# A change to a kernel

A Trainium2 kernel in Tile. Each change is traced through the code before it is run; then its result is given, and at the end why.

## The inputs

From the reference program:

~~~python
D_MODEL = 1024
BATCH = 1
SEQ = 512
DEPTH = 2
N_MIXERS = 4
HEAD_DIM = 64
ROPE_THETA = 500000.0
ROT_DIM = HEAD_DIM // 4
Q_BLOCK = 128
A_HEADS = 16
A_KV_HEADS = 4
A_WINDOW = 128
B_HEADS = 16
B_Q_RANK = 384
B_KV_RANK = 256
B_NOPE = 64
B_ROPE = 32
B_V = 64
C_HEADS = 16
C_KV_HEADS = 4
C_CMP_LEN = 32
C_CMP_STRIDE = 16
C_CMP_HIDDEN = 128
C_SEL_LEN = 64
C_N_SEL = 16
C_WINDOW = 512
D_HEADS = 8
D_SUB = 64
M_GROUPS = 4
M_PER_GROUP = 8
M_EXPERTS = M_GROUPS * M_PER_GROUP
M_TOPK = 2
M_HIDDEN = 512
LN_EPS = 1e-5
RMS_EPS = 1e-6
D_MIX = D_MODEL
N_GROUPS = 4
GROUP_WIDTH = D_MIX // N_GROUPS
N_HEADS_GROUP = GROUP_WIDTH // HEAD_DIM
CONF_KERNEL = 31
SHORT_KERNEL = 3
FFN_KERNEL = 3
D_FF = 2816
BLOCK_Q = 128
RET_CHUNK = 128
ROPE_BASE = 10000.0
NORM_EPS = 1e-6
N_IN_SLICES = 12
D_IN = N_IN_SLICES * GROUP_WIDTH
_drawn_inputs = setup_inputs
def setup_inputs(seed=0):
    out = dict(first_inputs(seed))
    for name, value in second_inputs(seed + 1).items():
        if name != "x":
            out[name + "_2"] = value
    return out
def setup_inputs(seed=0):
    import zlib
    import numpy as np
    out = dict(_drawn_inputs(seed))
    spreads = {}
    factors = {'b_q_norm': 7.01, 'b_kv_norm': 3.987, 'conf_dw_b_2': 2.848, 'conf_ln_b_2': 5.999}
    for name, (base, spread) in spreads.items():
        noise = np.random.default_rng([zlib.crc32(name.encode()), seed]).standard_normal(out[name].shape)
        drawn = base * np.exp(spread * noise) if base else spread * noise
        out[name] = jnp.asarray(drawn.astype(out[name].dtype))
    for name, factor in factors.items():
        out[name] = (out[name] * factor).astype(out[name].dtype)
    return out
~~~

## The kernel

This version passes the check below. Parts that the changes do not touch are left out, as marked.

~~~python
import math
from contextlib import ExitStack
import numpy as np
import concourse.bass as bass
import concourse.tile as tile
from concourse import mybir
from concourse.bass import ds
F32 = mybir.dt.float32
F32R = mybir.dt.float32r
BF16 = mybir.dt.bfloat16
I32 = mybir.dt.int32
AF = mybir.ActivationFunctionType
ALU = mybir.AluOpType
AX = mybir.AxisListType.X
PSUM = bass.MemoryType.PSUM
T = 512
D = 1024
NT = 4
BIG = 1.0e30
LOW = -3.0e38
ALPHA = (2 * 2) ** 0.25
LN_EPS = 1e-5
RMS_EPS = 1e-6
NE = 32
CAP = 64
NB = 34
NWT = 17
OVERFLOW = True
FF = 2816
# ... lines 30 to 33 left out
    def rope_table(inv):
        ang = (pos[:, None] * inv[None, :].astype(f)).astype(f).astype(np.float64)
        cos, sin = np.cos(ang).astype(f), np.sin(ang).astype(f)
        t = np.stack([np.concatenate([cos, cos], 1), np.concatenate([-sin, sin], 1)], 1)
        n = t.shape[2]
        return np.ascontiguousarray(t.reshape(NT, 128, 2, n).transpose(1, 0, 2, 3).reshape(128, NT * 2 * n))
    def inv_rope(rot):
        half = rot // 2
        return (f(1.0) / np.power(f(500000.0), np.arange(half, dtype=f) * f(2.0 / rot), dtype=f)).astype(f)
# ... lines 43 to 70 left out
    def __init__(self, b, n):
        self.tiles = []
        self.grow(b, n)
    def grow(self, b, n):
        for i in range(0, n, 2):
            if n - i >= 2:
                self.tiles.append((b.bt([128, 2, T], F32R, "xh"), b.bt([128, 2, T], F32R, "xl")))
            else:
                t = b.bt([128, 2, T], F32R, "xhl")
                self.tiles.append((t[:, 0:1], t[:, 1:2]))
    def pair(self, k):
        return self.tiles[k // 2]
    def __getitem__(self, k):
        h, l = self.tiles[k // 2]
        return h[:, k % 2], l[:, k % 2]
class Build:
    def __init__(self, tc, I, out, ctx):
        self.tc, self.nc, self.I, self.out = tc, tc.nc, I, out
        nc = self.nc
        pool = lambda n, **k: ctx.enter_context(tc.tile_pool(name=n, bufs=1, **k))
        self.cst = pool("cst")
        self.bigp = pool("bigp")
        self.wtp = pool("wtp")
        self.smp = pool("smp")
# ... lines 95 to 97 left out
        self.live = self.stream = self.n = 0
        self.queue, self.ready, self.taken = [], [], []
        self.h = [self.cst.tile([128, D], F32, name=f"h{c}") for c in range(NT)]
        self.mhalf = self.cst.tile([128, 1], F32, name="mhalf")
# ... lines 102 to 105 left out
    def late_consts(self):
        for n, w in (("ones", 128), ("iota", CAP), ("desc", 8), ("upper", 128), ("blk", 128), ("blk2", 2)):
            setattr(self, n, self.const("t_" + n, [128, w]))
        self.ident16 = self.cst.tile([128, 128], BF16, name="ident16")
        self.nc.vector.tensor_copy(self.ident16, self.ident)
    def const(self, name, shape):
        t = self.cst.tile(shape, F32, name=name)
        self.nc.sync.dma_start(t, self.I[name])
        return t
    def nm(self, p):
        self.n += 1
        return f"{p}{self.n}"
    def bt(self, shape, dt=F32, name="b"):
        self.live += 1
        assert self.live <= NB, "big slots"
        return self.bigp.tile(shape, dt, name=self.nm(name), tag="big", bufs=NB)
    def free(self, n=1):
        self.live -= n
        assert self.live >= 0
        self.pump()
    def wt(self, shape, dt=F32, name="w"):
        return self.wtp.tile(shape, dt, name=self.nm(name), tag="wt", bufs=NWT)
    def sm(self, cols, name="s"):
        if cols <= 16:
            return self.smp.tile([128, cols], F32, name=self.nm(name), tag="sm", bufs=40)
        return self.smp.tile([128, cols], F32, name=self.nm(name), tag="sml", bufs=8)
    def ps(self, shape, name="p", dt=F32):
        return self.psp.tile(shape, dt, name=self.nm(name), tag="ps", bufs=8)
    def push(self, specs, cap):
        self.queue.extend((sp, cap) for sp in specs)
        self.pump()
    def recap(self, cap):
        self.queue = [(sp, cap) for sp, _ in self.queue]
        self.pump()
    def pump(self):
        while self.queue:
            (parts, shape, split), cap = self.queue[0]
            cost = 2 if split else 1
            if self.live + cost + split > NB or self.stream + cost > cap:
                return
            self.queue.pop(0)
            self.live += cost
            self.stream += cost
            self.ready.append((self.load(parts, shape, split), cost))
    def load(self, parts, shape, split):
        nc = self.nc
        st = self.bigp.tile(shape, F32, name=self.nm("st"), tag="big", bufs=NB)
# ... lines 153 to 156 left out
        hi = self.bigp.tile(shape, F32R, name=self.nm("hi"), tag="big", bufs=NB)
        lo = self.bigp.tile(shape, F32R, name=self.nm("lo"), tag="big", bufs=NB)
# ... lines 159 to 164 left out
    def take(self):
        assert self.ready, (self.live, self.stream)
        t, cost = self.ready.pop(0)
        self.taken.append(cost)
        return t
    def done(self):
        n = sum(self.taken)
        self.taken = []
        self.stream -= n
        self.free(n)
    def spec(self, ap, k0, nk, c0, n):
        src = ap[k0 * 128:(k0 + nk) * 128, c0:c0 + n].rearrange("(k p) c -> p k c", p=128)
        return ([(lambda t: t, src)], [128, nk, n], True)
    def spec_tm(self, ap, c0, n=512, ks=None):
        ks = list(range(ap.shape[0] // 128)) if ks is None else ks
        return [self.spec(ap, ks[i], min(2, len(ks) - i), c0, n) for i in range(0, len(ks), 2)]
    def mm3(self, p, ah, al, bh, bl, first, last):
        nc = self.nc
        nc.tensor.matmul(p, ah, bh, start=first, stop=False)
        nc.tensor.matmul(p, ah, bl, start=False, stop=False)
        nc.tensor.matmul(p, al, bh, start=False, stop=last)
# ... lines 186 to 219 left out
    def fm(self, xT, consume):
        hi, lo = self.take()
        p = self.ps([128, T])
        for k in range(8):
            self.mm3(p, hi[:, k], lo[:, k], xT[k][0], xT[k][1], k == 0, k == 7)
        self.done()
        consume(p)
    def split_to(self, hi, lo, src):
        self.nc.scalar.activation(hi, src, AF.Copy)
        self.nc.vector.tensor_tensor(out=lo, in0=src, in1=hi.bitcast(F32), op=ALU.subtract)
    def rstd(self, var, eps, out=None):
        nc = self.nc
        n = var.shape[1]
        r = self.sm(n)
        nc.gpsimd.tensor_scalar(r, var, eps, None, op0=ALU.add)
        nc.gpsimd.tensor_tensor(r, r, self.mhalf.to_broadcast([128, n]), op=ALU.pow)
        return r
    def brow(self, *vs):
        t = self.bt([128, D], F32, "gb")
        n = 0
        for v in vs:
            w = v.shape[-1]
            self.nc.sync.dma_start(t[:, n:n + w], v.rearrange("(o d) -> o d", o=1).broadcast_to([128, w]))
            n += w
        return t
    def ln_chunk(self, c, gb):
        nc = self.nc
        h = self.h[c]
        st = self.sm(12)
        for j in range(2):
            nc.vector.bn_stats(st[:, 6 * j:6 * j + 6], h[:, 512 * j:512 * j + 512])
        mv = self.sm(2)
        nc.vector.bn_aggr(mv, st)
        r = self.rstd(mv[:, 1:2], LN_EPS)
        nc.vector.scalar_tensor_tensor(h, h, mv[:, 0:1], gb[0], op0=ALU.subtract, op1=ALU.mult)
        nc.vector.scalar_tensor_tensor(h, h, r, gb[1], op0=ALU.mult, op1=ALU.add)
# ... lines 256 to 268 left out
    def later(self, c, fn):
        self.tq.append((c, fn))
    def flush(self, upto=NT):
        while self.tq and self.tq[0][0] <= upto:
            self.tq.pop(0)[1]()
    def rope(self, x, tab, nh, half):
        nc = self.nc
        n = nh * half * 2
        tmp = self.sm(n) if n <= 128 else self.wt([128, n], F32, "rp")
        tmp = tmp.rearrange("p (h d) -> p h d", d=2 * half)
        cos = tab[:, 0:1, :].to_broadcast([128, nh, 2 * half])
        s0 = tab[:, 1:2, 0:half].to_broadcast([128, nh, half])
        s1 = tab[:, 1:2, half:2 * half].to_broadcast([128, nh, half])
        nc.vector.tensor_tensor(out=tmp[:, :, 0:half], in0=x[:, :, half:2 * half], in1=s0, op=ALU.mult)
        nc.vector.tensor_tensor(out=tmp[:, :, half:2 * half], in0=x[:, :, 0:half], in1=s1, op=ALU.mult)
        nc.vector.tensor_tensor(out=x, in0=x, in1=cos, op=ALU.mult)
        nc.vector.tensor_tensor(out=x, in0=x, in1=tmp, op=ALU.add)
    def step(self, n=1):
        for _ in range(n):
            next(self.bg, None)
    def weave(self, *gens):
        gens = list(gens)
        while gens:
            for g in list(gens):
                try:
                    next(g)
                except StopIteration:
                    gens.remove(g)
    def specs_a(self):
        w = self.I["a_w_in"][0]
        s = self.spec_tm(w, 1024) + self.spec_tm(w, 0) + self.spec_tm(w, 512)
        wo = self.I["a_w_o"][0]
        o = []
        for half in range(2):
            for gp in range(2):
                v = wo[gp * 512:(gp + 1) * 512, half * 512:(half + 1) * 512].rearrange("(q f d) c -> q d f c", q=2, f=4)
                for f in (0, 2):
                    o.append(([((lambda t, q=q: t[q * 64:(q + 1) * 64]), v[q][:, f:f + 2]) for q in range(2)], [128, 2, 512], True))
        return s, o
    def layer_a(self):
        nc, I = self.nc, self.I
# ... lines 310 to 313 left out
        self.ident = self.const("t_ident", [128, 128])
        self.push(s[:4], 20)
        rt = self.wt([128, NT, 2, 16], F32, "rt")
        nc.sync.dma_start(rt.rearrange("p a b c -> p (a b c)"), I["t_rope_a"])
# ... lines 318 to 320 left out
        nc.sync.dma_start(sink, I["a_sinks"][0:1].broadcast_to([128, 16]))
        self.push(s[4:], 16)
        self.push(o, 12)
        xT = self.xT = XT(self, 8)
        for c in range(NT):
# ... lines 326 to 328 left out
        def eat(dst, nh):
            def f(t, p):
                d = dst[t // 2][:, t % 2]
                nc.scalar.copy(d, p)
                self.rope(d[:, :nh * 64].rearrange("p (h d) -> p h d", d=64)[:, :, 0:16], rt[:, t], nh, 8)
            return f
        k8 = list(range(8))
        for _ in self.tm_block(xT, k8, eat(kv, 4), lag=0):
            pass
        self.late_consts()
        for _ in self.tm_block(xT, k8, eat(qq[0], 8)):
# ... lines 340 to 348 left out
        def tr_q(q):
            qTs = [self.bt([128, 2, T], F32, "qT") for _ in range(2)]
            qT.extend(qTs[j // 2][:, j % 2] for j in range(4))
            for j in range(4):
                p = self.ps([128, T])
                for t in range(NT):
                    nc.tensor.transpose(p[:, t * 128:(t + 1) * 128], qq[q][t // 2][:, t % 2, j * 128:(j + 1) * 128], self.ident)
                (nc.vector.tensor_copy if j % 2 else nc.scalar.copy)(qT[4 * q + j], p)
# ... lines 357 to 372 left out
    def attn_a(self, q, qT, kT, kv, oT, mask, sink):
# ... lines 374 to 376 left out
        for b in range(NT + 1):
            cur = None
            if b < NT:
# ... lines 380 to 384 left out
                for g in range(2):
                    for i in range(2):
                        pe[g, i] = self.ps([128, 2, 256])
                    for m in range(2):
                        for i in range(2):
                            r = slice(i * 64, (i + 1) * 64)
                            nc.tensor.matmul(pe[g, i][:, m, :wd], qT[4 * q + 2 * g + m][r, bs], kT[2 * q + g][r, kb0:kb0 + wd], start=True, stop=True)
                mx, nm, es, sums = self.sm(8), self.sm(8), self.sm(8), self.sm(8)
                hs = slice(8 * q, 8 * q + 8)
                P = {}
# ... lines 395 to 402 left out
            if prev is not None:
                P0, nkb = prev
                PT = []
# ... lines 406 to 413 left out
            if b < NT:
                nc.vector.scalar_tensor_tensor(nm, mx, scale, sink[:, hs], op0=ALU.mult, op1=ALU.max)
                nc.vector.tensor_tensor(out=es, in0=sink[:, hs], in1=nm, op=ALU.subtract)
                nc.vector.tensor_scalar(nm, nm, -1.0, None, op0=ALU.mult)
                for h in range(8):
                    x = P[h][:, :wd]
                    nc.scalar.activation(x, x, AF.Exp, bias=nm[:, h:h + 1], scale=scale, accum_out=sums[:, h:h + 1])
                nc.scalar.activation(es, es, AF.Exp)
            yield
# ... lines 423 to 442 left out
    def proj_ln(self, oT, gb, side, at, nfree):
        nc = self.nc
        def eat(half):
            def f(t, p):
                hc = self.h[t][:, half * 512:(half + 1) * 512]
                nc.vector.scalar_tensor_tensor(hc, hc, ALPHA, p, op0=ALU.mult, op1=ALU.add)
                if half:
                    self.ln_chunk(t, gb)
                    self.after(t)
            return f
        k8 = list(range(8))
        main = self.tm_block_k(oT, k8, eat(0))
        for i, _ in enumerate(side):
            for _ in range(at.get(i, 0)):
                next(main)
        for _ in main:
            pass
        self.free(nfree)
        self.recap(NB)
        for _ in self.tm_block(oT, k8, eat(1), lag=2):
            pass
        self.free(2)
    def specs_moe(self, l):
        g, u, d = self.I["moe_w_gate"][l], self.I["moe_w_up"][l], self.I["moe_w_down"][l]
        s = []
        for p in range(NE // 2):
            for w in (g, u):
                for k in (0, 2, 4, 6):
                    for e in (2 * p, 2 * p + 1):
                        s.append(([(lambda t: t, w[e].rearrange("(p k) c -> p k c", k=8)[:, k:k + 2])], [128, 2, 512], False))
            for k in range(4):
                for e in (2 * p, 2 * p + 1):
                    s.append(([(lambda t: t, d[e].rearrange("(p k) c -> p k c", k=4)[:, k:k + 1])], [128, 1, 1024], False))
        return s
    def moe_begin(self, l):
        nc, I = self.nc, self.I
        self.hh = [self.bt([128, D], F32R, "hh") for _ in range(NT)]
        self.hl = [self.bt([128, D], F32R, "hl") for _ in range(NT)]
        self.wr = self.rt.tile([128, 8, 36], F32, name=self.nm("wr"), tag="wr")
        nc.sync.dma_start(self.wr[:, :, 0:4], I["moe_w_group"][l].rearrange("(k p) c -> p k c", p=128))
        nc.sync.dma_start(self.wr[:, :, 4:36], I["moe_w_expert"][l].rearrange("(k p) c -> p k c", p=128))
        self.L = self.rt.tile([128, NT, 36], F32, name=self.nm("L"), tag="L")
    def moe_chunk(self, c):
        nc = self.nc
        h = self.h[c]
        xs = []
        for j in range(2):
            p = self.ps([128, 4, 128])
            for k in range(4):
                d0 = (4 * j + k) * 128
                nc.tensor.transpose(p[:, k], h[:, d0:d0 + 128], self.ident)
            x = self.wt([128, 4, 128], F32, "xr")
            (nc.vector.tensor_copy if j else nc.scalar.copy)(x, p)
            xs.append(x)
        pl = self.ps([128, 128])
        for k in range(8):
            nc.tensor.matmul(pl[:36], self.wr[:, k], xs[k // 4][:, k % 4], start=(k == 0), stop=(k == 7))
        lt = self.sm(128)
        nc.vector.tensor_copy(lt[:36], pl[:36])
        p2 = self.ps([128, 36])
        nc.tensor.transpose(p2, lt[:36], self.ident[:36, :36])
        nc.vector.tensor_copy(self.L[:, c], p2)
    def moe_parts(self, c):
        nc = self.nc
        nc.scalar.activation(self.hh[c], self.h[c], AF.Copy)
        nc.gpsimd.tensor_tensor(out=self.hl[c], in0=self.h[c], in1=self.hh[c].bitcast(F32), op=ALU.subtract)
    def rtile(self, shape):
        n = int(np.prod(shape[1:]))
        t = self.rt.tile([128, n], F32, name=self.nm("r"), tag="rs" if n <= 32 else "rb", bufs=8 if n <= 32 else 4)
        if len(shape) == 3:
            return t.rearrange("p (a b) -> p a b", a=shape[1])
        return t.rearrange("p (a b c) -> p a b c", a=shape[1], b=shape[2])
    def first_max(self, out, x, n, shape):
        nc = self.nc
        m = self.sm(NT)
        nc.vector.tensor_reduce(m, x, axis=AX, op=ALU.max)
        nc.vector.tensor_tensor(out=out, in0=x, in1=m[:, :, None].to_broadcast(shape), op=ALU.is_equal)
        nc.vector.tensor_tensor(out=out, in0=out, in1=self.desc[:, None, 0:n].to_broadcast(shape), op=ALU.mult)
        k = self.sm(NT)
        nc.vector.tensor_reduce(k, out, axis=AX, op=ALU.max)
        nc.vector.tensor_tensor(out=out, in0=out, in1=k[:, :, None].to_broadcast(shape), op=ALU.is_equal)
        return m
    def route(self):
        nc = self.nc
        L = self.L
# ... lines 528 to 556 left out
        R = self.rt.tile([128, NT, 32], F32, name=self.nm("R"), tag="R")
# ... lines 558 to 575 left out
        Wt = self.rt.tile([128, NT, 32, 3], BF16, name=self.nm("Wt"), tag="Wt")
# ... lines 577 to 581 left out
    def moe_onehot(self, st):
        nc = self.nc
        P = self.wt([128, NT, 2, CAP], F32R, "P")
        sh = [128, NT, 2, CAP]
        nc.vector.tensor_tensor(out=P, in0=st["R"][:, :, :, None].to_broadcast(sh),
                                in1=self.iota[:, None, None, :].to_broadcast(sh), op=ALU.is_equal)
        P16 = self.wt([128, NT, 2 * CAP], BF16, "P16")
        P = P.rearrange("p c e j -> p c (e j)")
        nc.gpsimd.tensor_copy(P16, P.bitcast(F32))
        st["P"], st["P16"] = P, P16
    def moe_gather(self, st):
# ... lines 593 to 614 left out
        C = self.wt([128, NT, 128], F32R, "C")
        nc.scalar.copy(C, pc)
        st.update(xg=xg, ws=ws, C=C)
    def moe_xT(self, st):
        nc = self.nc
        st["xT"] = []
        for kh in range(2):
            p = self.ps([128, 4, 128])
            for k in range(4):
                nc.tensor.transpose(p[:, k], st["xg"][kh][:, k], self.ident)
            x = self.wt([128, 4, 128], F32, "xT")
            (nc.vector.tensor_copy if kh else nc.scalar.copy)(x, p)
            st["xT"].append(x)
    def moe_in(self, st, take):
        nc = self.nc
        p = self.ps([128, 512])
        for k in range(0, 8, 2):
            we = [take(), take()]
            for kk in (k, k + 1):
                for e in range(2):
                    r = slice(e * 64, (e + 1) * 64)
                    nc.tensor.matmul(p[r], st["xT"][kk // 4][:, kk % 4, r], we[e][:, kk - k], start=(kk == 0), stop=(kk == 7))
            self.done()
        return p
    def moe_gate(self, st, take):
        p = self.moe_in(st, take)
        st["sg"] = self.wt([128, 512], F32, "sg")
        self.nc.scalar.activation(st["sg"], p, AF.Silu)
    def moe_up(self, st, take):
        p = self.moe_in(st, take)
        hid = st["hid"] = self.wt([128, 4, 128], F32, "hid")
        self.nc.vector.tensor_tensor(out=hid.rearrange("s k p -> s p k"), in0=st["sg"].rearrange("s (p k) -> s p k", k=4),
                                     in1=p.rearrange("s (p k) -> s p k", k=4), op=ALU.mult)
    def moe_hT(self, st):
        nc = self.nc
        p = self.ps([128, 4, 128])
        for k in range(4):
            nc.tensor.transpose(p[:, k], st["hid"][:, k], self.ident)
        st["hT"] = self.wt([128, 4, 128], F32, "hT")
        nc.scalar.copy(st["hT"], p)
    def moe_down(self, st, take):
        nc = self.nc
        pd = [self.ps([128, 512]) for _ in range(2)]
        for k in range(4):
            we = [take(), take()]
            for j in range(2):
                for e in range(2):
                    r = slice(e * 64, (e + 1) * 64)
                    nc.tensor.matmul(pd[j][r], st["hT"][:, k, r], we[e][:, 0, j * 512:(j + 1) * 512], start=(k == 0), stop=(k == 3))
            self.done()
        st["y"] = []
        for j in range(2):
            yh, yl = self.wt([128, 512], F32R, "yh"), self.wt([128, 512], F32R, "yl")
            nc.scalar.activation(yh, pd[j], AF.Copy, scale=st["ws"])
            nc.vector.scalar_tensor_tensor(yl, pd[j], st["ws"], yh.bitcast(F32), op0=ALU.mult, op1=ALU.subtract)
            st["y"].append((yh, yl))
    def moe_combine(self, st, first, last=None):
        nc = self.nc
        for i in range(8):
            j, c = (i % 2, i // 2) if last else (i // 4, i % 4)
            yh, yl = st["y"][j]
            py = self.ps([128, 512])
            nc.tensor.matmul(py, st["C"][:, c], yh, start=True, stop=False)
            nc.tensor.matmul(py, st["C"][:, c], yl, start=False, stop=True)
            hc = self.h[c][:, j * 512:(j + 1) * 512]
            nc.vector.scalar_tensor_tensor(hc, hc, ALPHA if first else 1.0, py, op0=ALU.mult, op1=ALU.add)
            if last and j:
                last(c)
    def moe_main(self, l, before, last):
        np_ = NE // 2
        sts = [{"R": self.R[:, :, 2 * p:2 * p + 2], "W": self.Wt[:, :, 2 * p:2 * p + 2]} for p in range(np_)]
        self.moe_onehot(sts[0])
        self.moe_gather(sts[0])
        self.moe_xT(sts[0])
        for p, st in enumerate(sts):
            if p == 2:
                self.moe_combine(sts[p - 1], False)
                if OVERFLOW:
                    self.moe_overflow(l)
                self.recap(26)
            nx = sts[p + 1] if p + 1 < np_ else None
            if nx:
                self.moe_onehot(nx)
            else:
                self.free(8)
                before()
            self.moe_gate(st, self.take)
            if p and p != 2:
                self.moe_combine(sts[p - 1], p == 1)
            self.moe_up(st, self.take)
            if nx:
                self.moe_gather(nx)
            self.moe_hT(st)
            if nx:
                self.moe_xT(nx)
            self.moe_down(st, self.take)
        self.moe_combine(sts[-1], False, last)
    def moe_overflow(self, l):
        nc, tc, I = self.nc, self.tc, self.I
        R = self.rt.tile([128, NT, 32], F32, name=self.nm("Rx"), tag="Rx")
        Wt = self.rt.tile([128, NT, 32, 3], BF16, name=self.nm("Wx"), tag="Wx")
        m = self.sm(1)
        nc.vector.tensor_copy(R, self.R)
        nc.vector.tensor_copy(Wt, self.Wt)
        nc.vector.tensor_reduce(m, R.rearrange("p c e -> p (c e)"), axis=AX, op=ALU.max)
        p = self.ps([128, 128])
        nc.tensor.transpose(p[:1], m, self.ident)
        mi = self.rt.tile([1, 1], I32, name=self.nm("mi"), tag="mi")
        nc.vector.tensor_reduce(mi, p[:1], axis=AX, op=ALU.max)
        most = nc.values_load(mi[0:1, 0:1], min_val=0, max_val=T)
        with tc.If(most > CAP):
            with tc.For_i(0, (T - 1) // CAP, 1):
                nc.vector.tensor_scalar(R, R, float(-CAP), None, op0=ALU.add)
                with tc.For_i(0, NE // 2, 1) as p:
                    def dyn():
                        for w in (I["moe_w_gate"][l], I["moe_w_up"][l]):
                            v = w.rearrange("(a two) (p k) c -> a two p k c", two=2, k=8)
                            for k in (0, 2, 4, 6):
                                for e in range(2):
                                    yield v[ds(p, 1), e, :, k:k + 2], [128, 2, 512]
                        v = I["moe_w_down"][l].rearrange("(a two) (p k) c -> a two p k c", two=2, k=4)
                        for k in range(4):
                            for e in range(2):
                                yield v[ds(p, 1), e, :, k:k + 1], [128, 1, 1024]
                    it = dyn()
                    def take():
                        src, shape = next(it)
                        t = self.bigp.tile(shape, F32, name=self.nm("dy"), tag="big", bufs=NB)
                        nc.sync.dma_start(t, src.rearrange("a p k c -> (a p) k c"))
                        return t
                    st = {"R": R[:, :, 0:2], "W": Wt[:, :, 0:2]}
                    self.moe_onehot(st)
                    self.moe_gather(st)
                    self.moe_xT(st)
                    self.moe_gate(st, take)
                    self.moe_up(st, take)
                    self.moe_hT(st)
                    self.moe_down(st, take)
                    self.moe_combine(st, False)
                    tmp = self.rtile([128, NT, 32])
                    nc.vector.tensor_copy(tmp[:, :, 0:30], R[:, :, 2:32])
                    nc.vector.tensor_copy(tmp[:, :, 30:32], R[:, :, 0:2])
                    nc.vector.tensor_copy(R, tmp)
                    tmp = self.rt.tile([128, NT, 32, 3], BF16, name=self.nm("wx"), tag="wx")
                    nc.vector.tensor_copy(tmp[:, :, 0:30], Wt[:, :, 2:32])
                    nc.vector.tensor_copy(tmp[:, :, 30:32], Wt[:, :, 0:2])
                    nc.vector.tensor_copy(Wt, tmp)
    def specs_b(self):
        I = self.I
        w = I["b_w_down"][0]
        a = self.spec_tm(w, 0) + [self.spec(w, 0, 6, 512, 160), self.spec(w, 6, 2, 512, 160)]
        g = []
        for i in range(4):
            uq = I["b_w_uq"][0]
            g += [self.spec(uq, 0, 2, i * 384, 384), self.spec(uq, 2, 1, i * 384, 384)]
            v = I["b_w_ukv"][0].rearrange("(k p) (h n d) -> p k n h d", p=128, n=2, d=64)
            parts = [((lambda t, k=k, n=n: t[:, k, n]), v[:, k, n, 4 * i:4 * i + 4]) for k in range(2) for n in range(2)]
            g.append((parts, [128, 2, 2, 4, 64], True))
        o = self.spec_tm(I["b_w_o"][0], 0) + self.spec_tm(I["b_w_o"][0], 512)
        return a, g, o
    def layer_b(self):
        nc, I = self.nc, self.I
        mask = self.wt([128, 512], F32, "mask")
        nc.sync.dma_start(mask, I["t_mask_b"])
        rt = self.wt([128, NT, 2, 32], F32, "rt")
        nc.sync.dma_start(rt.rearrange("p a b c -> p (a b c)"), I["t_rope_b"])
        gains = self.brow(I["b_q_norm"][0], I["b_kv_norm"][0])
        wd = [self.take() for _ in range(6)]
        cq, ckv = XT(self, 3), XT(self, 2)
        pkr = self.ps([128, T])
        def w(b, k):
            if b == 0:
                hi, lo = wd[k // 2]
                return hi[:, k % 2], lo[:, k % 2]
            hi, lo = wd[4 + k // 6]
            return hi[:, k % 6], lo[:, k % 6]
        def down(t):
            self.flush(t)
            s = slice(t * 128, (t + 1) * 128)
            c0, c1 = self.wt([128, 512], F32, "c0"), self.wt([128, 256], F32, "c1")
            nc.gpsimd.memset(c1[:, 128:160], 0.0)
            jk = self.wt([128, 512], F32, "jk")
            ss = self.sm(4)
            pp = [self.ps([128, 512]), self.ps([128, 512])[:, :160]]
            for b in (1, 0):
                for k in range(8):
                    xh, xl = self.xT[k]
                    self.mm3(pp[b], xh[:, s], xl[:, s], *w(b, k), k == 0, k == 7)
                if b:
                    nc.scalar.copy(c1[:, :128], pp[1][:, :128])
                    nc.vector.tensor_copy(c1[:, 192:224], pp[1][:, 128:160])
                    nc.scalar.activation(jk[:, 0:128], pp[1][:, 0:128], AF.Square, accum_out=ss[:, 2:3])
                    self.rope(c1[:, 192:224].rearrange("p (h d) -> p h d", h=1), rt[:, t], 1, 16)
                    nc.gpsimd.tensor_copy(c1[:, 160:192], c1[:, 192:224])
            nc.scalar.activation(jk[:, :384], pp[0][:, :384], AF.Square, accum_out=ss[:, 0:1])
            nc.scalar.activation(jk[:, 384:512], pp[0][:, 384:512], AF.Square, accum_out=ss[:, 1:2])
            nc.vector.tensor_copy(c0, pp[0])
            nc.vector.tensor_tensor(out=ss[:, 1:2], in0=ss[:, 1:2], in1=ss[:, 2:3], op=ALU.add)
            nc.vector.tensor_scalar(ss[:, 0:1], ss[:, 0:1], 1.0 / 384, None, op0=ALU.mult)
            nc.vector.tensor_scalar(ss[:, 1:2], ss[:, 1:2], 1.0 / 256, None, op0=ALU.mult)
            r = self.rstd(ss[:, 0:2], RMS_EPS)
            nc.vector.scalar_tensor_tensor(c0[:, :384], c0[:, :384], r[:, 0:1], gains[:, 0:384], op0=ALU.mult, op1=ALU.mult)
            nc.vector.scalar_tensor_tensor(c0[:, 384:512], c0[:, 384:512], r[:, 1:2], gains[:, 384:512], op0=ALU.mult, op1=ALU.mult)
            nc.vector.scalar_tensor_tensor(c1[:, 0:128], c1[:, 0:128], r[:, 1:2], gains[:, 512:640], op0=ALU.mult, op1=ALU.mult)
            def rest():
                nc.tensor.transpose(pkr[:96, s], c1[:, 128:224], self.ident)
                p, p2 = self.ps([128, 4, 128]), self.ps([128, 4, 128])
                for f in range(3):
                    nc.tensor.transpose(p[:, f], c0[:, f * 128:(f + 1) * 128], self.ident)
                nc.tensor.transpose(p2[:, 0], c0[:, 384:512], self.ident)
                nc.tensor.transpose(p2[:, 1], c1[:, 0:128], self.ident)
                for x, k, src in ((cq, 0, p[:, 0:2]), (cq, 2, p[:, 2:3]), (ckv, 0, p2[:, 0:2])):
                    hi, lo = x.pair(k)
                    self.split_to(hi[:, :, s], lo[:, :, s], src)
            return rest
        Q, V, K = {}, {}, {}
        ring = [self.bt([128, 2, T], F32, "kr") for _ in range(2)]
        def q_step(g, t, ws):
            if t == 0:
                Q[g] = [self.bt([128, 2, 2, 192], F32, "q") for _ in range(2)]
                ws += [self.take(), self.take()]
            s = slice(t * 128, (t + 1) * 128)
            p = self.ps([128, 512])[:, :384]
            for k in range(3):
                hi, lo = ws[k // 2]
                self.mm3(p, cq[k][0][:, s], cq[k][1][:, s], hi[:, k % 2], lo[:, k % 2], k == 0, k == 2)
            if t == 3:
                self.done()
            d = Q[g][t // 2][:, t % 2]
            nc.scalar.copy(d.rearrange("p j (x d) -> p j x d", d=64)[:, :, 0:3:2],
                           p.rearrange("p (j e d) -> p j e d", j=2, d=96)[:, :, :, 0:64])
            x = p.rearrange("p (j e d) -> p j e d", j=2, d=96)[:, :, :, 64:96]
            o = d[:, :, 64:128].rearrange("p j (e d) -> p j e d", e=2)
            tmp = self.sm(128).rearrange("p (j e d) -> p j e d", j=2, e=2)
            tab = rt[:, t]
            sh = [128, 2, 2, 16]
            nc.vector.tensor_tensor(out=tmp[:, :, :, 0:16], in0=x[:, :, :, 16:32], in1=tab[:, 1:2, None, 0:16].to_broadcast(sh), op=ALU.mult)
            nc.vector.tensor_tensor(out=tmp[:, :, :, 16:32], in0=x[:, :, :, 0:16], in1=tab[:, 1:2, None, 16:32].to_broadcast(sh), op=ALU.mult)
            nc.vector.tensor_tensor(out=o, in0=x, in1=tab[:, 0:1, None, :].to_broadcast([128, 2, 2, 32]), op=ALU.mult)
            nc.gpsimd.tensor_tensor(out=o, in0=o, in1=tmp, op=ALU.add)
        def k_step(u, ws):
            if u % 2 == 0:
                ws.append(self.take())
            hi, lo = ws[0]
            f = lambda t, k: t[:, k, 0, 2 * (u % 2):2 * (u % 2) + 2].rearrange("p h d -> p (h d)")
            p = self.ps([128, T])
            for k in range(2):
                self.mm3(p, f(hi, k), f(lo, k), ckv[k][0], ckv[k][1], k == 0, k == 1)
            nc.vector.tensor_copy(ring[0][:64, u % 2], p[:64])
            nc.vector.tensor_copy(ring[1][64:, u % 2], p[64:])
        def v_step(g, t, ws):
            hi, lo = ws[0]
            if t == 0:
                V[g] = self.bt([128, NT, 4, 64], F32, "v")
            s = slice(t * 128, (t + 1) * 128)
            f = lambda w, k: w[:, k, 1].rearrange("p h d -> p (h d)")
            p = self.ps([128, 512])[:, :256]
            for k in range(2):
                self.mm3(p, ckv[k][0][:, s], ckv[k][1][:, s], f(hi, k), f(lo, k), k == 0, k == 1)
            if t == 3:
                self.done()
            (nc.scalar.copy if t % 2 else nc.vector.tensor_copy)(V[g][:, t].rearrange("p h d -> p (h d)"), p)
        def group(g):
            ws, wk = [], []
            for t in range(NT):
                q_step(g, t, ws)
                yield
            k_step(2 * g, wk)
            yield
            k_step(2 * g + 1, wk)
            yield
            for t in range(NT):
                v_step(g, t, wk)
                yield
        def fill():
            for g in range(4):
                yield from group(g)
            self.free(5)
# ... lines 893 to 895 left out
        def T_(u):
# ... lines 897 to 905 left out
            if u % 2:
                del Q[u // 2]
                self.free(2)
        def blocks(big, small, i):
            return [big[:, 896:1024], small[:, 256 * i:256 * i + 256], big[:, 512:896], big[:, 0:512]]
        def S_(u):
            small = self.wt([128, 512], F32, "Ps")
# ... lines 913 to 915 left out
            for i in range(2):
                big = self.bt([128, D], F32, "P")
                p2, p3 = self.ps([128, 512]), self.ps([128, 512])
                src = [p2[:, 384:512], p1[:, 256 * i:256 * i + 256], p2[:, 0:384], p3]
                dst = blocks(big, small, i)
                m = 96 + 32 * i
                order = (3, 2, 0, 1) if i else (1, 3, 2, 0)
# ... lines 923 to 933 left out
        def E_(u, mx, rs):
            for i in range(2):
                for b in (3, 2, 0, 1):
                    j = 4 * i + b
                    nc.scalar.activation(P[u][i][b], P[u][i][b], AF.Exp, bias=mx[:, j:j + 1], scale=scale, accum_out=rs[:, j:j + 1])
        def N_(u, rs):
            for i in range(2):
                nc.vector.reciprocal(rs[:, 4 * i:4 * i + 4], rs[:, 4 * i:4 * i + 4])
                for b in (3, 2, 1, 0):
                    x, r = P[u][i][b], rs[:, 4 * i + b:4 * i + b + 1]
                    if b == 3:
                        nc.scalar.activation(x, x, AF.Copy, scale=r)
                    else:
                        nc.vector.tensor_scalar(x, x, r, None, op0=ALU.mult)
        def PT_(u):
            PT[u] = self.transpose_causal(P.pop(u))
            self.free(2)
        def PV_(u):
            po = self.causal_pv(PT.pop(u), lambda kb, i: V[u // 2][:, kb, 2 * (u % 2) + i])
            self.split_to(*oT[u], po)
            if u % 2:
                del V[u // 2]
                self.free(1)
# ... lines 957 to 969 left out
        for _ in range(8):
# ... lines 971 to 976 left out
        for _ in range(4):
# ... lines 978 to 1002 left out
    def colparam(self, ap, n):
        r = ap.shape[0] if len(ap.shape) == 2 else 1
        t = self.rt.tile([128, r, n], F32, name=self.nm("cp"), tag=f"cp{r * n}", bufs=8 if r * n < 8 else 2)
        v = ap.rearrange("r (n p) -> p r n", p=128) if len(ap.shape) == 2 else ap.rearrange("(r n p) -> p r n", r=1, p=128)
        for i in range(r):
            self.nc.sync.dma_start(t[:, i], v[:, i])
        return t if len(ap.shape) == 2 else t[:, 0]
    def spec_fm(self, ap, c0):
        return ([(lambda t: t, ap[:, c0:c0 + 128].rearrange("(k p) c -> p k c", p=128))], [128, 8, 128], True)
    MIX_ORDER = (2, 3, 4, 5, 0, 1, 6, 7)
    def specs_mix(self, l):
        w, wo = self.I["w_in_2"][l], self.I["w_out_2"][l]
        fm = lambda *cs: [self.spec_fm(w, c * 128) for c in cs]
        a = fm(2, 3, 0, 1)
        b = fm(4, 6, 5, 7) + self.spec_tm(w, 1024) + self.spec_tm(w, 1536) + fm(20, 21, 22, 23, 16, 17, 18, 19)
        o = self.spec_tm(wo, 0, ks=self.MIX_ORDER) + self.spec_tm(wo, 512, ks=self.MIX_ORDER)
        return a, b, o
    def pre_norm(self, g, c):
        nc = self.nc
        x = self.bt([128, D], F32, "xn")
        ss = self.sm(1)
        nc.scalar.activation(x, self.h[c], AF.Square, accum_out=ss)
        nc.vector.tensor_scalar(ss, ss, 1.0 / D, None, op0=ALU.mult)
        r = self.rstd(ss, RMS_EPS)
        nc.vector.scalar_tensor_tensor(x, self.h[c], r, g, op0=ALU.mult, op1=ALU.mult)
        def f():
            self.t_chunk([x[:, 0:512], x[:, 512:1024]], c)
            self.free(1)
        return f
    def post_half(self, g, src, c, ss, sg):
        nc = self.nc
        jk = self.wt([128, 512], F32, "jk")
        nc.scalar.activation(jk, src, AF.Square, accum_out=ss[:, 0:1])
        nc.vector.tensor_tensor(out=sg, in0=src, in1=g[:, 0:512], op=ALU.mult)
    def post_norm(self, g, src, c, ss, sg):
        nc = self.nc
        jk = self.wt([128, 512], F32, "jk")
        x = self.wt([128, 512], F32, "pn")
        nc.scalar.activation(jk, src, AF.Square, accum_out=ss[:, 1:2])
        nc.vector.tensor_tensor(out=x, in0=src, in1=g[:, 512:1024], op=ALU.mult)
        nc.vector.tensor_scalar(ss[:, 2:3], ss[:, 0:1], ss[:, 1:2], 1.0 / D, op0=ALU.add, op1=ALU.mult)
        r = self.rstd(ss[:, 2:3], RMS_EPS)
        for s, y in ((slice(0, 512), sg), (slice(512, 1024), x)):
            nc.vector.scalar_tensor_tensor(self.h[c][:, s], y, r, self.h[c][:, s], op0=ALU.mult, op1=ALU.add)
    def fm_split(self, n, consume):
        ws = [self.take() for _ in range(n)]
        pp = [self.ps([128, T]) for _ in range(n)]
        for s in (slice(0, 384), slice(384, 512)):
            self.flush(2 if s.start == 0 else 3)
            xT = self.xT
            for (hi, lo), p in zip(ws, pp):
                for k in range(8):
                    self.mm3(p[:, s], hi[:, k], lo[:, k], xT[k][0][:, s], xT[k][1][:, s], k == 0, k == 7)
        self.done()
        for i, p in enumerate(pp):
            consume(i, p)
    def rope_to(self, dst, src, tab, nh, half):
        nc = self.nc
        n = nh * half * 2
        tmp = self.wt([128, n], F32, "rp").rearrange("p (h d) -> p h d", d=2 * half)
        nc.vector.tensor_tensor(out=tmp[:, :, 0:half], in0=src[:, :, half:2 * half], in1=tab[:, 1:2, 0:half].to_broadcast([128, nh, half]), op=ALU.mult)
        nc.vector.tensor_tensor(out=tmp[:, :, half:2 * half], in0=src[:, :, 0:half], in1=tab[:, 1:2, half:2 * half].to_broadcast([128, nh, half]), op=ALU.mult)
        nc.vector.tensor_tensor(out=dst, in0=src, in1=tab[:, 0:1, :].to_broadcast([128, nh, 2 * half]), op=ALU.mult)
        nc.gpsimd.tensor_tensor(out=dst, in0=dst, in1=tmp, op=ALU.add)
    def mix(self, l):
        nc, I = self.nc, self.I
# ... lines 1069 to 1080 left out
        mT.tiles = [None] * 4
        def put(k, hi_src, lo_eng=None):
            if mT.tiles[k // 2] is None:
                mT.tiles[k // 2] = (self.bt([128, 2, T], F32R, "mh"), self.bt([128, 2, T], F32R, "ml"))
            hi, lo = mT[k]
            nc.scalar.activation(hi, hi_src, AF.Copy)
            (lo_eng or nc.vector).tensor_tensor(out=lo, in0=hi_src, in1=hi.bitcast(F32), op=ALU.subtract)
        acc, cin = [], []
        def eat_c(i, p):
            if i < 2:
                x = self.wt([128, T], F32, "ci")
                nc.scalar.activation(x, p, AF.Tanh, scale=0.5)
                cin.append(x)
            else:
                x = cin[i - 2]
                nc.vector.scalar_tensor_tensor(x, x, 1.0, p, op0=ALU.add, op1=ALU.mult)
        def taps():
            for m in range(2):
                a, x = self.wt([128, T], F32, "acc"), cin[m]
                acc.append(a)
                nc.vector.tensor_scalar(a, x, conv[:, 30, m:m + 1], convb[:, m:m + 1], op0=ALU.mult, op1=ALU.add)
                yield
                for s in range(1, 31):
                    nc.vector.scalar_tensor_tensor(a[:, s:], x[:, :T - s], conv[:, 30 - s, m:m + 1], a[:, s:], op0=ALU.mult, op1=ALU.add)
                    yield
# ... lines 1106 to 1113 left out
        def sb(j):
# ... lines 1115 to 1118 left out
            for b in (3, 2, 0, 1):
                for i in range(2):
                    r = slice(i * 64, (i + 1) * 64)
                    nc.tensor.matmul(src[i][b], qT[r, b * 128:(b + 1) * 128], kT[r, :(b + 1) * 128], start=True, stop=True)
            part = lambda big, small, i: [big[:, 896:1024], small[:, i], big[:, 512:896], big[:, 0:512]]
            z, u, m = [], [], []
            for i in range(2):
# ... lines 1126 to 1157 left out
            PT = self.transpose_causal(z)
# ... lines 1159 to 1162 left out
        def eat_v(v, rt_):
            def f(t, p):
                o = 0 if v is vs else 256
                nc.scalar.copy(v[:, t], p[:, o:o + 256])
                d4 = lambda x: x.rearrange("p (h d) -> p h d", d=64)
                self.rope_to(d4(rt_[:, t]), d4(p[:, 256 - o:512 - o]), rot[:, t], 4, 32)
                self.step(5)
            return f
        def eat_s(d, scale):
            def f(p):
                nc.scalar.activation(d, p, AF.Copy, scale=scale)
                self.step(5)
            return f
        S = [sb(0), sb(1)]
# ... lines 1177 to 1208 left out
        def tr_r(j):
            for b in range(2):
                p = self.ps([128, T])
                for t in range(NT):
                    nc.tensor.transpose(p[:, t * 128:(t + 1) * 128], rqt[b][:, t, j * 128:(j + 1) * 128], self.ident)
                (nc.vector.tensor_copy if b else nc.scalar.copy)(rqk[j][:, b], p)
        var = self.ps([128, NT, 2, 2])
        oc = []
        def ret(j):
# ... lines 1218 to 1225 left out
            S = []
            for i in range(2):
                big = self.bt([128, D], F32, "S")
                S.append([big[:, 0:512], big[:, 512:896], small[:, i], big[:, 896:1024]])
            for b in range(NT):
                for i in range(2):
# ... lines 1232 to 1264 left out
        def sc_c(p):
            c = self.wt([128, T], F32, "c")
            nc.scalar.copy(c, p)
            cs.append(c)
        def sc_h(p):
            m = len(ys)
            c = cs[m]
            nc.vector.tensor_tensor(out=c, in0=c, in1=p, op=ALU.mult)
            y = self.wt([128, T], F32, "y")
            nc.vector.tensor_scalar(y, c, scw[:, 2, m:m + 1], None, op0=ALU.mult)
            for s in (1, 2):
                nc.vector.scalar_tensor_tensor(y[:, s:], c[:, :T - s], scw[:, 2 - s, m:m + 1], y[:, s:], op0=ALU.mult, op1=ALU.add)
            ys.append(y)
        def r_g(p):
            sg = self.wt([128, T], F32, "rsg")
            nc.scalar.activation(sg, p, AF.Silu)
            sgs.append(sg)
        def sc_b(m):
            def f(p):
                nc.vector.tensor_tensor(out=ys[m], in0=ys[m], in1=p, op=ALU.mult)
                put(6 + m, ys[m])
            return f
# ... lines 1287 to 1314 left out
        R = [ret(0), ret(1)]
# ... lines 1316 to 1348 left out
        self.gp = self.brow(self.pre) if self.pre is not None else None
        sg, sss = [], []
        def eat0(t, p):
            if t % 2 == 0 and parts is None:
                b = self.bt([128, 2, 512], F32, "sg")
                sg.extend((b[:, 0], b[:, 1]))
            ss = self.sm(3)
            sss.append(ss)
            if parts is not None:
                x = parts[t][:, 0:512]
                nc.vector.tensor_tensor(out=x, in0=x, in1=p, op=ALU.add)
                sg.append(x)
                p = x
            self.post_half(gpost, p, t, ss, sg[t])
        def eat1(t, p):
            if parts is not None:
                x = parts[t][:, 512:1024]
                nc.vector.tensor_tensor(out=x, in0=x, in1=p, op=ALU.add)
                p = x
            self.post_norm(gpost, p, t, sss[t], sg[t])
            self.after(t)
        for _ in self.tm_block_k(xT, order, eat0):
            pass
        for _ in self.tm_block(xT, order, eat1, lag=2):
            pass
        self.free(3 if parts is None else 1)
    def transpose_causal(self, P):
        nc = self.nc
        PT = [[None] * 4, [None] * 4]
        both = None
        for i in range(2):
            for kbs in ((0,), (1, 3), (2,)):
                if kbs == (2,) and i:
                    p, x, o = both
                else:
                    p, x, o = self.ps([128, 512]), self.wt([128, 512], F32, "PT"), 0
                for kb in kbs:
                    n = (NT - kb) * 128
                    for b in range(kb, NT):
                        nc.tensor.transpose(p[:, o + (b - kb) * 128:o + (b - kb + 1) * 128], P[i][b][:, kb * 128:(kb + 1) * 128], self.ident)
                    PT[i][kb] = x[:, o:o + n]
                    o += n
                if kbs == (2,) and i == 0:
                    both = p, x, o
                    continue
                (nc.scalar.copy if (kbs[0] + i) % 2 else nc.vector.tensor_copy)(x[:, :o], p[:, :o])
        return PT
    def causal_pv(self, PT, v):
        po = self.ps([128, T])
        for kb in range(NT):
            for i in range(2):
                self.nc.tensor.matmul(po[i * 64:(i + 1) * 64, kb * 128:], v(kb, i), PT[i][kb], start=(kb == 0), stop=(kb == NT - 1))
        return po
    def specs_ffn(self, l):
        I = self.I
        u, d = I["ffn_up_2"][l], I["ffn_down_2"][l]
        up = lambda i: [self.spec_fm(u, i * 128), self.spec_fm(u, FF + i * 128)]
        dn = lambda ks: self.spec_tm(d, 0, ks=ks) + self.spec_tm(d, 512, ks=ks)
        a = sum((up(i) for i in range(14)), []) + dn(list(range(14)))
        b = sum((up(i) for i in range(14, 22)), [])
        return a, b, dn(list(range(14, 22)))
    def ffn(self, l):
        nc, I = self.nc, self.I
        cw = self.colparam(I["ffn_conv_w_2"][l], 44)
        f = [self.bt([128, D], F32, "f") for _ in range(NT)]
        aT = {}
        cc = []
        def eat(m):
            def g(p):
                y = self.wt([128, T], F32, "cv")
                nc.scalar.activation(y, p, AF.Copy, scale=cw[:, 2, m:m + 1])
                for s in (1, 2):
                    nc.vector.scalar_tensor_tensor(y[:, s:], p[:, :T - s], cw[:, 2 - s, m:m + 1], y[:, s:], op0=ALU.mult, op1=ALU.add)
                cc.append(y)
                if m < 22:
                    nc.scalar.activation(y, y, AF.Silu)
                    return
                a, b = cc[-2:]
                cc.clear()
                nc.gpsimd.tensor_tensor(out=a, in0=a, in1=b, op=ALU.mult)
                t = self.bt([128, 2, T], F32R, "a")
                aT[m - 22] = t[:, 0], t[:, 1]
                self.split_to(t[:, 0], t[:, 1], a)
            return g
        def put(half):
            def g(t, p):
                nc.scalar.copy(f[t][:, half * 512:(half + 1) * 512], p)
            return g
        self.fm_split(2, lambda i, p: eat(22 * i)(p))
        xT = self.xT
        for i in range(1, 14):
            self.fm(xT, eat(i))
            self.fm(xT, eat(22 + i))
        for half in range(2):
            for _ in self.tm_block_k(aT, list(range(14)), put(half)):
                pass
        self.free(14)
        for i in range(14, 22):
            self.fm(xT, eat(i))
            self.fm(xT, eat(22 + i))
        self.free(8)
        self.recap(10)
        self.out_norm(aT, list(range(14, 22)), I["norm_ffn_post_2"][l], f)
        self.free(12)
    def run(self):
        nc, I = self.nc, self.I
        def to_moe(l):
            def f(c):
                if c == 0:
                    self.moe_begin(l)
                    self.push(self.specs_moe(l), 2)
                self.moe_parts(c)
                self.later(c, lambda: self.moe_chunk(c))
            return f
        def to_next(c):
            if c == 0:
                self.xT = None
            f = self.pre_norm(self.gp, c)
            if c == NT - 1:
                self.free(1)
            self.later(c, f)
        for l in range(2):
            self.after = to_moe(l)
            if l == 0:
                self.layer_a()
            else:
                self.layer_b()
            self.flush()
            self.route()
            def before():
                if l == 0:
                    a, g, o = self.specs_b()
                    self.push(a, 12)
                    self.push(g, 16)
                    self.push(o, 8)
                else:
                    a, b, o = self.specs_mix(0)
                    self.push(a, 10)
                    self.push(b + o, 8)
                    self.gp = self.brow(I["norm_mix_pre_2"][0])
                self.gb = [self.brow(I["ln_g"][l, 1]), self.brow(I["ln_b"][l, 1])]
            def last(c):
                self.ln_chunk(c, self.gb)
                if c == NT - 1:
                    self.free(2)
                if l:
                    to_next(c)
                else:
                    if c == 0:
                        self.xT = None
                    self.later(c, lambda: self.t_chunk([self.h[c][:, 0:512], self.h[c][:, 512:1024]], c))
            self.moe_main(l, before, last)
        for l in range(2):
            a, b, o = self.specs_ffn(l)
            self.after = to_next
            self.pre = I["norm_ffn_pre_2"][l]
            self.push(a + b, 8)
            self.push(o, 8)
            self.mix(l)
            if l == 0:
                self.pre = I["norm_mix_pre_2"][1]
                a, b, o = self.specs_mix(1)
                self.push(a + b + o, 8)
            else:
                self.pre = None
                self.after = lambda c: nc.sync.dma_start(self.out[0, c * 128:(c + 1) * 128], self.h[c])
            self.ffn(l)
_INS = ["x", "a_w_in", "a_sinks", "a_w_o", "b_w_down", "b_q_norm", "b_kv_norm", "b_w_uq", "b_w_ukv", "b_w_o",
        "moe_w_group", "moe_w_expert", "moe_w_gate", "moe_w_up", "moe_w_down", "ln_g", "ln_b",
        "norm_mix_pre_2", "norm_mix_post_2", "norm_ffn_pre_2", "norm_ffn_post_2", "w_in_2", "conf_dw_w_2", "conf_dw_b_2",
        "conf_ln_g_2", "conf_ln_b_2", "ret_norm_g_2", "sc_conv_w_2", "w_out_2", "ffn_up_2", "ffn_conv_w_2", "ffn_down_2"]
def kernel(**inputs):
    import concourse.bacc as _bacc
    from concourse.bass_utils import run_bass_kernel_spmd as _run
    nc = _bacc.Bacc("TRN2", target_bir_lowering=False, num_devices=1)
    arrays, aps = {}, {}
    given = {n: np.ascontiguousarray(inputs[n]) for n in _INS}
    given.update(host_constants())
    for name, a in given.items():
        arrays[f"in_{name}_dram"] = a
        aps[name] = nc.dram_tensor(f"in_{name}_dram", a.shape, mybir.dt.from_np(a.dtype), kind="ExternalInput").ap()
    out = nc.dram_tensor("out_0_dram", (1, T, D), F32, kind="ExternalOutput").ap()
    with tile.TileContext(nc) as tc:
        with ExitStack() as ctx:
            Build(tc, aps, out, ctx).run()
    r = _run(nc, [arrays], core_ids=[0])
    return r.results[0]["out_0_dram"]
~~~

## The check

Each version is built for the chip and then run in the instruction-level simulator with its race detector on. The run must end, and the outputs must be finite and agree with the reference within bounds. A version can fail by a data race, a semaphore race, a deadlock, NaN or inf, wrong values, a read of memory that it has not written, or a refusal by the build. The simulator fills memory that was never written with NaN and refuses most reads of bytes that still belong to an earlier tile. Tile gives a tile its slot at its first write; tiles of one tag take their slots in the order in which the code first writes them, while other ready work may be reordered; a deadlock over slots is found when the kernel is built. The race detector takes semaphore waits and drains, with what follows from them, as order. Queue order serves between TensorE's matmuls and transposes, except in the row-tile case below; on another engine it does not order a compute instruction's write after an earlier compute instruction's read, whatever the distance. It also counts as data races, when nothing orders them, two engines on one PSUM bank and 32-partition quadrant, reads included; two matmuls from different row tiles of one tiling mode into one bank and quadrant; and two Pool instructions in which different Q7 cores both read or both write the same 16 partitions, the cores being counted from each operand's start partition. A wait on an engine's compute instruction covers its earlier compute instructions. Most reads of SBUF or PSUM bytes last written under another tensor's name are refused, padding included.

## Change 1, to the kernel above

~~~diff
--- before.py
+++ after.py
@@ -1456,7 +1456,7 @@
             def f(c):
                 if c == 0:
                     self.moe_begin(l)
-                    self.push(self.specs_moe(l), 2)
+                    self.push(self.specs_moe(l), 18)
                 self.moe_parts(c)
                 self.later(c, lambda: self.moe_chunk(c))
             return f
~~~

### Trace

1. The diff has one hunk, in `to_moe(l).f`. The cap passed with `self.specs_moe(l)` goes from 2 to 18. It touches the pool tag `big` (`bufs=NB`, 34 slots), the counters `live` and `stream`, and when the expert-weight DMAs issue. No shape, index, PSUM bank or engine is altered.

2. What does the cap admit? The specs carry `False` for split, so in `pump` `cost` is 1 and the test is `self.live + cost + split > NB or self.stream + cost > cap`. Formerly two expert tiles were ahead; now up to 18, always with `live` at most 34. A tile is [128, 2, 512] or [128, 1, 1024] F32, 4096 bytes per partition either way, like most other big tiles printed. The slot size and total space stay as they were.

3. Can a later `bt` trip `assert self.live <= NB`? `moe_begin` takes its 8 tiles before the push. After it, `moe_parts`, `moe_chunk`, `ln_chunk`, the one-hot, transpose, gate, up, down and combine steps call only `wt`, `sm`, `ps` or `rt`. Parts of `route`, `moe_gather` and `tm_block` are left out. The next printed `bt` calls are the `brow` calls in and after `before()`, which follow `self.free(8)` at p = 15. By then `self.recap(26)` at p = 2 has replaced the cap, so the counts equal the former ones.

4. Does FIFO order hold? `specs_moe` gives 16 gate/up tiles and 8 down tiles per pair, 24 in all. `moe_in` takes two per step over four steps, twice; `moe_down` takes two over four steps. `ready.append` and `ready.pop(0)` keep this order at any depth. Output weights of the projection queued earlier stay ahead of the expert tiles.

5. Slot order at the push: slots come at the first write, so the weight loads precede the first writes of `hh[0]`, `hl[0]` and the rest, which come in `moe_parts`. Can the weights starve them? `live` already counts those eight, so 8 + 18 = 26, and whatever else is live is bounded by 34. Tiles still read by the half-1 projection are released by matmuls whose weights were queued earlier; their PSUM consumers write `self.h`, not a big tile. The loads may wait, but the printed lines give no path by which the projection waits for them.

6. The overflow block is the sharp place: its `take` calls `self.bigp.tile(... tag="big", bufs=NB)` without raising `live`. At p = 2, `moe_combine` and `moe_overflow(l)` run before `self.recap(26)`. Held then: 8 of `hh`/`hl` and at most 18 prefetched tiles that are consumed only after the loop. The two `gb` tiles are gone by `self.free(2)` in `proj_ln`. 34 - 26 = 8 slots are left.

7. Are eight slots enough? First trip: `we = [take(), take()]` needs two, and four matmuls read them. The second trip takes two more, and so on; the fifth reuses slots whose matmuls came four trips earlier. Down does the same in pairs over k = 0..3. A minimum of two suffices, so the last pair is served as well. A cap of 26 there would have left none; 18 does not reach that.

8. Might a prefetch be issued inside the runtime loop? `self.done()` there sums an empty `taken`, since the loop's `take` appends nothing, and `free(0)` calls `pump`. Before the loop the final `done()` of p = 1 already pumped until `stream` was 18, so the test blocks; 48 of 384 tiles have been consumed, and the queue is far from empty. Nothing is recorded in the If.

9. Loads written before the loop and read after it: is the wait kept? Two such tiles already crossed this loop; sixteen more differ only in number. Their first writes precede the loop's big tiles in tag order, so they cannot slide behind it. The Trainium skill says DMA completion is not FIFO per issuing engine, but Tile places a semaphore wait on each reader, so no order is borrowed from the queue.

10. After `recap(26)`, `stream` refills to 26 and `live` to 34, as before. No fault is found. The riskiest new condition is slot supply in `moe_overflow`, closed by `self.stream + cost > cap` with 8 + 18 = 26 against `NB = 34`. The forecast is a pass, with slot handling in the left-out code as the residual doubt.

Verdict before the run: it passes the check (chance of passing: 88 in 100).

### Result

The version deadlocked.

~~~text
DeadlockException: Deadlock detected!
Tile dy549_2522 (needed by I-2438, BassTileConditionalBlock from kernel.py::725) is waiting for a slot of tag 'big' of pool 'bigp' (bufs=34); only 26 of that tag's slots are held (by hh308_1597, hh309_1598, hh310_1599, hh311_1600, hl312_1601, hl313_1602, hl314_1603, hl315_1604, st472_2207, st473_2209, st484_2250, st485_2252, st486_2258, st487_2260, st488_2266, st489_2268, st490_2274, st491_2276, st509_2346, st510_2348, st511_2354, st512_2356, st513_2362, st514_2364, st515_2370, st516_2372), but this control-flow block can't start until as many are free as its body uses.
If the tiles on a line above must be live at the same time, raise bufs= for their tag or give some of them another tag.
  line 1531, in kernel: with tile.TileContext(nc) as tc:
~~~

## Trying a fix

The message holds 26 of 34 `big` slots: eight `hh`/`hl` tiles and eighteen `st` tiles. Eight are free, and the control-flow block that needs `dy549_2522` cannot start until as many are free as its body uses. That body calls `take` sixteen times in gate and up and eight times in down, 24 tiles. Cap 2 left 34 - 8 - 2 = 24. Cap 18 leaves 8, and the eighteen prefetched tiles are read only after the block, so they cannot be released first. Step 7 reused slots inside the body, where two would do; the block start refutes that. The changed `push` line set this off. A repair must drain the prefetch to two tiles before `moe_overflow`. Lowering the cap at p = 1 does so and keeps depth 18 for the projection and pair 0.

~~~diff
--- before.py
+++ after.py
@@ -688,4 +688,6 @@
         self.moe_xT(sts[0])
         for p, st in enumerate(sts):
+            if p == 1:
+                self.recap(2)
             if p == 2:
                 self.moe_combine(sts[p - 1], False)
~~~

Pair 1 consumes 24 tiles. With cap 2, `stream` falls from 18 to 2 over eight `done` calls, then each further step empties it and `pump` loads two, so both `take` calls find tiles. At the block 8 + 2 = 10 slots are held and 24 are free, as in the passing kernel. The queue then holds only expert specs. The remaining risk is slot order around the deeper push in layer 1's projection, partly left out; it weighs little. Chance of passing: 91 in 100.

The patched version passed the check.

The run confirms that dropping to cap 2 at p = 1 lets the build order both layers' overflow blocks; the patched version was not run on a chip. It shows that 24 free slots suffice, not that 24 is the least. "A repair must drain the prefetch to two tiles" is too strong: the runs show that 8 free slots are too few and 24 enough, and no number between them was tried. The count of 24 is taken from the printed `take` calls; part of `moe_gather`, which the body also calls, is left out. The patch cures the fault but gives up the deeper prefetch through pair 1.

## Why change 1 failed

The rule is the message's own, read for this kernel: the control-flow block starts only when as many slots of `big` are free as its body allocates tiles from that tag. Tiles whose readers are ordered after the block cannot be released to let it start. The same `take` stood in the passing kernel, where cap 2 protected it: with `hh` and `hl`, that cap left as many slots as `dyn` yields tiles, with none to spare by that count.

On a chip. The build stops while the instructions are being ordered, so no program exists and nothing reaches a chip.

The trace in hindsight. Step 7 went wrong: "A minimum of two suffices". It never checked that the block could start. Step 6 had the right supply, eight free slots, and noticed that `take` bypasses `live`; step 4 had the 24 tiles per pair. Neither compared the two numbers.

Step 7's comparison with a cap of 26, which would leave no slot, does not clear 18: the eight slots that 18 leaves were already too few. The runs do not show the largest cap that would pass.

Step 10 rests on 8 + 18 = 26 against `NB`, which omits the uncounted `dy` tiles. Step 2's "always with `live` at most 34" is true of the counter, but the counter does not bound the tiles of the tag.

To carry over. When a prefetch cap grows across a Tile control-flow block, count every tile that the block's body allocates from that tag and compare it with the slots left free at its start. As many free slots as tiles are enough. Do not count on slots that would fall free between trips inside the body to lower that number; writing the same tile again allocates no new one.
